# A change to a kernel

A Trainium2 kernel in Tile. Each change is traced through the code before it is run; then its result is given, and at the end why.

## The inputs

From the reference program:

~~~python
D_MODEL = 1024
BATCH = 1
SEQ = 512
DEPTH = 1
CTX_LEN = 256
GRID_W = 64
CHUNK = 64
EPS = 1e-6
GLA_HEADS = 4
GLA_DK = D_MODEL // 2
GLA_DV = D_MODEL
GLA_DK_HEAD = GLA_DK // GLA_HEADS
GLA_DV_HEAD = GLA_DV // GLA_HEADS
GLA_RANK = 16
GLA_TAU = 16.0
MLSTM_HEADS = 4
MLSTM_DK = D_MODEL // 2
MLSTM_DV = D_MODEL
MLSTM_DK_HEAD = MLSTM_DK // MLSTM_HEADS
MLSTM_DV_HEAD = MLSTM_DV // MLSTM_HEADS
MLSTM_CONV = 3
D_FF = -(-8 * D_MODEL // (3 * 256)) * 256
IN_SIZES = (GLA_DK, GLA_DK, GLA_DV, GLA_DV, 2 * GLA_RANK,
            MLSTM_DK, MLSTM_DK, MLSTM_DV, MLSTM_DV, 4 * MLSTM_HEADS,
            2 * D_MODEL)
N_IN = sum(IN_SIZES)
kernel_name = 'hybrid_gla_mlstm_prefix_dit_block'
_first_inputs = setup_inputs
_narrow_inputs = setup_inputs
~~~

The reference program's inputs, by name, type and shape:

~~~text
x: float32 [1, 512, 1024]
c: float32 [1, 1024]
ctx: float32 [1, 256, 1024]
c_ctx: float32 [1024]
w_ada: float32 [1, 1024, 6144]
b_ada: float32 [1, 6144]
norm1_g: float32 [1, 1024]
w_in: float32 [1, 1024, 8240]
gla_w_up: float32 [1, 2, 16, 512]
gla_b_dec: float32 [1, 2, 512]
gla_norm_g: float32 [1, 1024]
mlstm_conv_w: float32 [1, 3, 1024]
mlstm_conv_b: float32 [1, 1024]
mlstm_b_gate: float32 [1, 4, 4]
mlstm_norm_g: float32 [1, 1024]
w_br_gla: float32 [1, 1024, 1024]
w_br_mlstm: float32 [1, 1024, 1024]
w_out: float32 [1, 1024, 1024]
norm2_g: float32 [1, 1024]
w_ffn_in: float32 [1, 1024, 5632]
w_ffn_out: float32 [1, 2816, 1024]
final_g: float32 [1024]
~~~

## The kernel

This version passes the check below. Parts that the changes do not touch are left out, as marked.

~~~python
from contextlib import ExitStack
import numpy as np
import concourse.bass as bass
import concourse.tile as tile
from concourse import mybir
from concourse._compat import with_exitstack
F32 = mybir.dt.float32
F32R = mybir.dt.float32r
I32 = mybir.dt.int32
AF = mybir.ActivationFunctionType
ALU = mybir.AluOpType
PSUM = bass.MemoryType.PSUM
P = 128
D = 1024
SEQ = 512
CTX = 256
TOK = CTX + SEQ
NK = D // P
GRID_W = 64
ROWS = SEQ // GRID_W
CH = 128
NCH = TOK // CH
H = 4
DKH = 128
DVH = 256
TAU = 16.0
NFF = 22
EPS = 1e-6
# ... lines 29 to 34 stand in the diff
V_N1 = 48
V_N2 = 56
V_FIN = 64
V_GN = 72
V_MN = 80
V_CW = 88
V_CB = 112
# ... lines 42 to 46 left out
def block_kernel(ctx: ExitStack, tc: tile.TileContext, a, out):
    nc = tc.nc
    vec, act, pool, pe, sync = nc.vector, nc.scalar, nc.gpsimd, nc.tensor, nc.sync
    cst = ctx.enter_context(tc.tile_pool(name="cst", bufs=1))
    wp = ctx.enter_context(tc.tile_pool(name="wp", bufs=1))
    bp = ctx.enter_context(tc.tile_pool(name="bp", bufs=1))
    sp = ctx.enter_context(tc.tile_pool(name="sp", bufs=1))
    pp = ctx.enter_context(tc.tile_pool(name="pp", bufs=1, space=PSUM))
    def blk(name, dt=F32):
        return bp.tile([P, BLK], dt, name=name, tag="blk", bufs=28)
    def mid(name):
        return bp.tile([P, EW], F32, name=name, tag="mid", bufs=8)
    def tmp(name, dt=F32):
        return bp.tile([P, 516], dt, name=name, tag="tmp", bufs=7)
    def psm(name):
        return pp.tile([P, 512], F32, name=name, tag="mm", bufs=4)
    def psx(name):
        return pp.tile([P, 512], F32, name=name, tag="mx", bufs=4)
    def small(name, n, bufs=2):
        return sp.tile([P, n], F32, name=name, tag=name, bufs=bufs)
    def vc(i, n=1):
        return vcol[:, i:i + n]
    def interleave(main, fill, n_fill=1):
        gens = [main, fill]
        while gens:
            for g in list(gens):
                for _ in range(n_fill if g is fill else 1):
                    if next(g, StopIteration) is StopIteration:
                        gens.remove(g)
                        break
    def chain(*gens):
        for g in gens:
            yield from g
    def drain(*gens):
        for g in gens:
            for _ in g:
                pass
    xb, cb = [], []
    for i in range(4):
        t = blk(f"xb{i}")
        sync.dma_start(t[:, :1024], a["x"][:, 2 * i:2 * i + 2, :])
        xb.append(t)
    cc = cst.tile([P, NK, 2], F32, name="cc")
    act.dma_start(cc, a["cc"])
    vcol = cst.tile([P, NV], F32, name="vcol")
# ... lines 92 to 103 stand in the diff
    mnegr = cst.tile([P, 2, P], F32R, name="mnegr")
    sel = cst.tile([P, 8], F32R, name="sel")
    def xk(k):
        return xb[k // 2][:, (k % 2) * 512:(k % 2) * 512 + 512]
    def ck(k):
        return cb[k // 4][:, (k % 4) * 256:(k % 4) * 256 + 256]
    silc = cst.tile([P, NK, 2], F32, name="silc")
    act.activation(silc, cc, AF.Silu)
    def rsqrt(v, n, nm):
        y = small("rs_y" + nm, n)
        t = small("rs_t" + nm, n)
        vec.tensor_scalar(y.bitcast(I32), v.bitcast(I32), 1, None, op0=ALU.logical_shift_right)
        vec.tensor_scalar(y.bitcast(I32), y.bitcast(I32), -1, 0x5F3759DF, op0=ALU.mult, op1=ALU.add)
        for _ in range(3):
            vec.tensor_tensor(t, y, y, op=ALU.mult)
# ... lines 119 to 129 stand in the diff
            pe.matmul(ps[:, 2 * t:2 * t + 2], lhsT=acc[:, t * P:(t + 1) * P], rhs=ones[:, 0:2], start=True, stop=True)
        v = small("msq" + nm, nt)
        vec.tensor_scalar(v, ps.rearrange("p (t two) -> p t two", two=2)[:, :nt, 0], 1.0 / D, EPS,
                          op0=ALU.mult, op1=ALU.add)
        r = rsqrt(v, nt, nm)
        bc = psx("bc" + nm)
        dg = tmp("dg")
        for t in range(nt):
            s = slice(t * P, (t + 1) * P)
# ... lines 139 to 144 stand in the diff
        act.activation(hi, t, AF.Identity, bias=shift)
        vec.scalar_tensor_tensor(lo, t, shift, hi.bitcast(F32), op0=ALU.add, op1=ALU.subtract)
# ... lines 147 to 180 stand in the diff
    def ul(k, s=slice(0, 512)):
        return ub[k][:, slice(s.start + 512, s.stop + 512)]
    def uch(k, s=slice(0, 256)):
        o = (k % 2) * 512
        return ucb[k // 2][:, slice(o + s.start, o + s.stop)]
# ... lines 186 to 226 stand in the diff
    def proj(w, ps, lat=True):
        for k in range(NK):
            if lat:
                mm3(ps, w[0][:, k, :], w[1][:, k, :], uh(k), ul(k), k == 0, k == NK - 1)
            else:
                mm3(ps[:, :256], w[0][:, k, :], w[1][:, k, :], uch(k), ucl(k), k == 0, k == NK - 1)
    def v_loads(wsrc, gq):
        return [wtile(wsrc[gq, i], (P, 2, 512)) for i in range(4)]
    def v_alloc(aug, nm):
        w_ = 257 if aug else 256
        vb = [blk(f"v{nm}{i}") for i in range(3)]
        return [vb[c // 2][:, (c % 2) * 2 * w_:(c % 2 + 1) * 2 * w_].rearrange("p (h d) -> p h d", d=w_)
                for c in range(NCH)]
    def v_proj(ws, v, aug):
        for c in (0, 1, 2, 3, 4, 5):
            ps = psm("ps_v")
            for k in range(NK):
                w = ws[k // 2]
                wh, wl = w[0][:, k % 2, :], w[1][:, k % 2, :]
                if c < 2:
                    s = slice(c * CH, (c + 1) * CH)
                    h_, l_ = uch(k, s), ucl(k, s)
                else:
                    s = slice((c - 2) * CH, (c - 1) * CH)
                    h_, l_ = uh(k, s), ul(k, s)
                pe.matmul(ps, lhsT=h_, rhs=wh, start=(k == 0), stop=False)
                pe.matmul(ps, lhsT=h_, rhs=wl, start=False, stop=False)
                pe.matmul(ps, lhsT=l_, rhs=wh, start=False, stop=(k == NK - 1))
            pv = ps.rearrange("p (h d) -> p h d", d=256)
            act.copy(v[c][:, :, 0:256], pv)
# ... lines 257 to 287 stand in the diff
    def gla_decay(h):
        dhs = (h, 4 + h)
        tz = blk(f"tz{h}")
        tz2 = tmp(f"tz2{h}")
        tzv = {h: ((tz[:, 0:256], 0, 2), (tz[:, 256:768], 2, 6)),
               4 + h: ((tz[:, 768:1024], 0, 2), (tz2[:, 0:512], 2, 6))}
        for dh in dhs:
            e = mid(f"E{dh}")
            ev = e.rearrange("p (c t) -> p c t", t=CH + 1)
            et[dh] = (e, ev)
# ... lines 298 to 304 stand in the diff
                vec.tensor_scalar(ev[:, c0:c1, 0], pv[:, :, 0], 0.0, 0.0, op0=ALU.min, op1=ALU.max)
                vec.tensor_scalar(ev[:, c0:c1, 1:129], pv, bcol, 0.0, op0=ALU.add, op1=ALU.min)
        yield
        act.activation(tz[:, :1024], tz[:, :1024], AF.Exp, scale=-1.0)
        act.activation(tz2[:, :512], tz2[:, :512], AF.Exp, scale=-1.0)
        act.activation(tz[:, :1024], tz[:, :1024], AF.Ln, bias=1.0)
        act.activation(tz2[:, :512], tz2[:, :512], AF.Ln, bias=1.0)
        for dh in dhs:
            e, ev = et[dh]
            for t, c0, c1 in tzv[dh]:
                inc = ev[:, c0:c1, 1:129]
                vec.tensor_tensor(inc, inc, t.rearrange("p (c t) -> p c t", t=CH), op=ALU.subtract)
            vec.tensor_tensor_scan(e, rmask, e, 0.0, op0=ALU.mult, op1=ALU.add)
            vec.tensor_copy(e64[:, dh, :], ev[:, :, 64])
            vec.tensor_tensor(ev, ev, e64[:, dh, :].unsqueeze(2).to_broadcast([P, NCH, 129]), op=ALU.subtract)
            vec.tensor_tensor(gl[:, dh, 0:5], ev[:, 0:5, 128], e64[:, dh, 1:6], op=ALU.add)
            vec.tensor_tensor(gl[:, dh, 5:6], ev[:, 5:6, 128], e64[:, dh, 0:1], op=ALU.add)
        yield
        qt = blk(f"qd{h}")
        for d, dh in enumerate(dhs):
            ev = et[dh][1]
            sg = (1.0 if d == 0 else -1.0) / TAU
            o = 1 - d
            act.activation(gl[:, dh], gl[:, dh], AF.Exp, scale=1.0 / TAU)
            qd[dh] = qt[:, d * 512:(d + 1) * 512].rearrange("p (c t) -> p c t", t=CH)
            act.activation(qd[dh], ev[:, 2:6, o:o + CH], AF.Exp, scale=sg)
            kd[dh] = ev[:, :, o:o + CH]
            act.activation(kd[dh], kd[dh], AF.Exp, scale=-sg)
        yield
    def gla_qk(h):
        if h == 0:
            for d in range(2):
                vec.tensor_tensor(kd[4 * d], kd[4 * d], kb0[:, :TOK].rearrange("p (c t) -> p c t", t=CH), op=ALU.mult)
        else:
            w = wtile(a["wgk"][h])
            pk = psm("ps_k")
            proj(w, pk)
            for d in range(2):
                kk = kd[4 * d + h][:, 2:6]
                vec.tensor_tensor(kk, pk.rearrange("p (c t) -> p c t", t=CH), kk, op=ALU.mult)
            yield
            pkc = psm("ps_kc")
            proj(w, pkc, False)
            for d in range(2):
                kk = kd[4 * d + h][:, 0:2]
                vec.tensor_tensor(kk, pkc[:, :256].rearrange("p (c t) -> p c t", t=CH), kk, op=ALU.mult)
            yield
        w = wtile(a["wgq"][h])
        pq = psm("ps_q")
        proj(w, pq)
        for d in range(2):
            q_ = qd[4 * d + h]
            vec.scalar_tensor_tensor(q_, pq.rearrange("p (c t) -> p c t", t=CH), QSCALE, q_,
                                     op0=ALU.mult, op1=ALU.mult)
        yield
    def cbc(ap, n=NCH):
        return ap.unsqueeze(2).to_broadcast([ap.shape[0], n, CH])
# ... lines 362 to 364 left out
    rrb = blk("rrb", F32R)
    gcol = cst.tile([P, NCH, 8], F32, name="gcol")
    wkc = cst.tile([P, NCH, 8], F32, name="wkc")
    emq = cst.tile([P, 4, 8], F32, name="emq")
    decb = cst.tile([P, 8, NCH], F32, name="decb")
    c6 = cst.tile([64, 6, NCH], F32, name="c6")
    def rev(ap):
        return ap[:, ::-1]
# ... lines 373 to 379 stand in the diff
        vec.tensor_scalar(gi[R, :TOK], gi[R, :TOK], vcol[R, V_BI:V_BI + 1], None, op0=ALU.add)
        act.activation(tf[R, :TOK], tf[R, :TOK], AF.Exp, scale=-1.0)
        act.activation(tf[R, :TOK], tf[R, :TOK], AF.Ln, bias=1.0)
        bsum, lf = tf, gf
        vec.tensor_tensor(lf[R, :TOK], gf[R, :TOK], tf[R, :TOK], op=ALU.subtract)
        yield
        vec.tensor_tensor_scan(bsum[0:32, :TOK], rmf[0:32], lf[0:32, :TOK], 0.0, op0=ALU.mult, op1=ALU.add)
        vec.tensor_tensor_scan(rev(bsum[32:64, :TOK]), rev(rmf[32:64]), rev(lf[32:64, :TOK]), 0.0,
                               op0=ALU.mult, op1=ALU.add)
        rst = blk("rst")
        g = rst[R, :TOK]
        vec.tensor_tensor(g, gi[R, :TOK], bsum[R, :TOK], op=ALU.subtract)
        vec.tensor_scalar(rmf, rmf, -1.0, BIG, op0=ALU.add, op1=ALU.mult)
        gmx = gi
        vec.tensor_tensor_scan(gmx[0:32, :TOK], rmf[0:32], g[0:32], -BIG, op0=ALU.add, op1=ALU.max)
        vec.tensor_tensor_scan(rev(gmx[32:64, :TOK]), rev(rmf[32:64]), rev(rst[32:64, :TOK]), -BIG,
                               op0=ALU.add, op1=ALU.max)
        yield
        bl, gm, mn, mc, gla, dec = (c6[:, i, :] for i in range(6))
        bv = bsum[R, :TOK].rearrange("p (c t) -> p c t", t=CH)
        gv = gmx[R, :TOK].rearrange("p (c t) -> p c t", t=CH)
# ... lines 401 to 413 left out
        vec.tensor_tensor(gla, gm, mc, op=ALU.max)
        vec.tensor_tensor(dec, mc, gla, op=ALU.subtract)
        vec.tensor_tensor(gv, gv, cbc(mc), op=ALU.max)
# ... lines 417 to 425 left out
        raw = blk("rb")
# ... lines 427 to 447 left out
        ps = psx("ps_tq")
        for c in range(4):
            pe.transpose(ps[:, c * 64:(c + 1) * 64], nbg[R, c * CH:(c + 1) * CH], ident[R, R])
        for src, dst in rows8(ps[:, :256].rearrange("p (c r) -> p c r", r=64), 0):
            act.activation(emq[:, :, dst], src, AF.Exp)
        ps = psx("ps_dec")
# ... lines 454 to 465 left out
    def gla_mix(h0, gv, go):
# ... lines 467 to 484 left out
        ts = {dh: blk(f"T{dh}") for h in hs_ for dh in (h, 4 + h)}
        t0 = {h: tmp(f"T0_{h}") for h in hs_}
        prev = {}
# ... lines 488 to 535 left out
        vec.scalar_tensor_tensor(dst, t, scale, dst, op0=ALU.mult, op1=ALU.mult)
# ... lines 537 to 544 left out
        ps = psm("ps_mk")
# ... lines 546 to 548 left out
        ps = psm("ps_mkc")
# ... lines 550 to 556 left out
        ps = psm("ps_mq")
# ... lines 558 to 560 left out
    def mlstm_mix(h0, mv, mo):
        hs_ = (h0, h0 + 1)
        pm, qs = {}, {}
        for h in hs_:
            pss = psx("ps_S")
# ... lines 566 to 589 left out
        def keys(cs, dirs):
# ... lines 591 to 594 left out
            for dd in dirs:
                t = tmp("kw")
                for x in range(2):
                    d = dd if dd is not None else x
                    dst = t[:, :512].rearrange("p (h c t) -> p h c t", h=2, t=P)[:, :, x]
                    src = ps.rearrange("p (h c t) -> p h c t", h=2, t=P)[:, :, x]
# ... lines 601 to 606 left out
        prev, seen = {}, set()
# ... lines 608 to 659 left out
    def gate(wsrc, func, dst, perm):
        w = wtile(wsrc)
        ps = psm("ps_g")
        proj(w, ps)
        if perm:
            act.activation(r3(dst), rowmaj(ps), func)
        else:
            act.activation(dst, ps, func)
    def halves(n, nm):
        bl_ = [blk(f"{nm}{i}") for i in range((n + 1) // 2)]
        return [bl_[i // 2][:, (i % 2) * 512:(i % 2) * 512 + 512] for i in range(n)]
    def to_feat(o_pairs, gate_, v0, nm):
        ys = []
        for j in range(8):
            ps = psx("ps_t" + nm)
            for t in range(4):
                o = (t % 2) * 512 + (j % 4) * P
                pe.transpose(ps[:, t * P:(t + 1) * P], o_pairs[j // 4][t // 2][:, o:o + P], ident)
            y = tmp("yf")[:, :512]
            vec.scalar_tensor_tensor(y, ps, vc(v0 + j), gate_[j], op0=ALU.mult, op1=ALU.mult)
            yb_ = blk(f"y{nm}{j}", F32R)
            split(yb_[:, 0:512], yb_[:, 512:1024], y)
            ys.append((yb_[:, 0:512], yb_[:, 512:1024]))
# ... lines 683 to 696 stand in the diff
        for i, cp in enumerate((act.copy, vec.tensor_copy)):
            s = slice(512 * i, 512 * i + 512)
            cp(t[:, s].rearrange("p (c r) -> p c r", r=ROWS),
               ub[k][:, s].bitcast(F32).rearrange("p (r c) -> p c r", c=GRID_W))
        ucm.append(t)
    ub[:] = ucm
    go.append([blk(f"go1{i}") for i in range(2)])
    interleave(gla_mix(2, gv, go[1]), chain(mlstm_qk(0), mlstm_qk(1)))
    ws = v_loads(a["wmv"], 0)
    mv = v_alloc(True, "m0")
    drain(v_proj(ws, mv, True))
    mo = [[blk(f"mo0{i}") for i in range(2)]]
    interleave(mlstm_mix(0, mv, mo[0]), chain(mlstm_qk(2), mlstm_qk(3)))
    ws = v_loads(a["wmv"], 1)
    mv = v_alloc(True, "m1")
    drain(v_proj(ws, mv, True))
    mo.append([blk(f"mo1{i}") for i in range(2)])
    p3 = halves(8, "p3_")
    def p3_gen():
        for j in range(8):
            gate(a["wp3"][j], AF.Silu, p3[j], True)
            yield
# ... lines 719 to 725 stand in the diff
        for j in range(32):
            wr = blk("wr")[:, :D]
            sync.dma_start(wr, a["wada_b"][:, j, :])
            pool.tensor_tensor(wr, wr, crow, op=ALU.mult)
            act.activation(wr, wr, AF.Identity, accum_out=ada[:, j:j + 1])
            yield
    def mm_tile(w, ps, ys, s=slice(0, 512)):
        for k in range(NK):
            mm3(ps, w[0][:, k, :], w[1][:, k, :], ys[k][0][:, s], ys[k][1][:, s], k == 0, k == NK - 1)
    ya = halves(8, "ya_")
    def branch_a():
        for j in range(8):
            gate(a["wp10"][j], AF.Sigmoid, ya[j], True)
            w = wtile(a["wbg"][j])
            ps = psm("ps_br")
            mm_tile(w, ps, yg)
            vec.tensor_tensor(ya[j], ps, ya[j], op=ALU.mult)
            yield
    interleave(branch_a(), ada_rows(), 4)
    vec.tensor_tensor(ada, ada, vc(V_BADA + 16, 32), op=ALU.add)
    g1c, sh2c, sc2c, g2c = (ada[:, 8 * i:8 * i + 8] for i in range(4))
    a2c = cst.tile([P, 8], F32, name="a2c")
    vec.scalar_tensor_tensor(a2c, sc2c, 1.0, vc(V_N2, 8), op0=ALU.add, op1=ALU.mult)
# ... lines 749 to 752 left out
    yb = []
    for j in range(8):
        pb = tmp("p10b")[:, :512]
        gate(a["wp10"][8 + j], AF.Sigmoid, pb, False)
        w = wtile(a["wbm"][j])
        ps = psm("ps_br")
        mm_tile(w, ps, ym)
        vec.tensor_tensor(pb, ps, pb, op=ALU.mult)
        y = tmp("yf")[:, :512]
        vec.tensor_tensor(r3(y), rowmaj(pb), r3(ya[j]), op=ALU.add)
        t = blk(f"yb{j}", F32R)
# ... lines 764 to 798 stand in the diff
            t = blk(f"h{j}", F32R)
            return t[:, 0:512], t[:, 512:1024]
        if j < 20:
            return [bp.tile([P, EW], F32R, name=f"h{j}_{i}", tag="mid", bufs=8)[:, :512] for i in range(2)]
        return [tmp(f"h{j}_{i}", F32R)[:, :512] for i in range(2)]
    def swiglu(pa, pb, j, s):
        sl = tmp("sl")[:, s]
# ... lines 806 to 827 stand in the diff
        swiglu(pab[0], pab[1], j, slice(0, 512))
    def ffn_out(ps, ws, s):
# ... lines 830 to 853 stand in the diff
    f = np.float32
    def feat(v):
        return np.asarray(v).reshape(-1, P).T
    def tiles(w):
        k, n = w.shape
        return np.ascontiguousarray(w.reshape(k // P, P, n // P, P).transpose(2, 1, 0, 3))
    def vpieces(w):
        return np.ascontiguousarray(w.reshape(4, 2, P, 2, 512).transpose(3, 0, 2, 1, 4))
    w_in = np.asarray(w_in)[0]
    w_ada = np.asarray(w_ada)[0]
    r = {}
    r["x"] = np.ascontiguousarray(np.asarray(x)[0].T.reshape(NK, P, SEQ).transpose(1, 0, 2))
# ... lines 866 to 873 stand in the diff
    gcols = w_in[:, 6176:6192].reshape(D, 4, 4)
    lrg[:, 32:36], lrg[:, 36:40] = gcols[:, 0], gcols[:, 2]
    lrg[:, 64:68], lrg[:, 68:72] = gcols[:, 1], gcols[:, 3]
    r["lrg"] = tiles(lrg)[0]
    r["wgq"] = tiles(w_in[:, 0:512])
    r["wgk"] = tiles(w_in[:, 512:1024])
    r["wgv"] = vpieces(w_in[:, 1024:2048])
    r["wp3"] = tiles(w_in[:, 2048:3072])
    r["wmqk"] = tiles(w_in[:, 3104:4128])
    r["wmv"] = vpieces(w_in[:, 4128:5152])
    r["wp8"] = tiles(w_in[:, 5152:6176])
    r["wp10"] = tiles(w_in[:, 6192:8240])
    wup = np.zeros((3, 2, 16, 2, 4, P), f)
    for d in range(2):
        wup[:, d, :, d] = np.asarray(gla_w_up)[0, d].reshape(16, 4, P)
    r["wup"] = wup.reshape(96, 8, P)
    r["wbg"] = tiles(np.asarray(w_br_gla)[0])
    r["wbm"] = tiles(np.asarray(w_br_mlstm)[0])
    r["wo"] = tiles(np.asarray(w_out)[0])
    wfi = tiles(np.asarray(w_ffn_in)[0]).reshape(2, NFF, P, NK, P)
# ... lines 894 to 905 left out
    v[:, V_BDEC:V_BDEC + 8] = feat(np.asarray(gla_b_dec)[0].reshape(-1))
    bg = np.asarray(mlstm_b_gate)[0]
# ... lines 908 to 911 left out
    r["ident"] = np.eye(P, dtype=f)
    m, l = np.arange(P)[:, None], np.arange(P)[None, :]
    r["mneg"] = np.ascontiguousarray(np.stack([np.where(m <= l, 0, -BIG), np.where(m >= l, 0, -BIG)], 1).astype(f))
    mask = np.ones((P, NCH, CH + 1), f)
    mask[:, :, 0] = 0
    r["rmask"] = mask.reshape(P, EW)
    m2 = np.ones((64, NCH, CH), f)
    m2[:32, :, 0] = 0
    m2[32:, :, CH - 1] = 0
    r["rmask2"] = m2.reshape(64, TOK)
    s = np.zeros((P, 8), f)
    for dh in range(8):
# ... lines 924 to 929 stand in the diff
    from concourse.bass_utils import run_bass_kernel_spmd as _run
    lay = _layout(**inputs)
    nc = _bacc.Bacc("TRN2", target_bir_lowering=False, num_devices=1)
    arrays, aps = {}, {}
    for name, v in lay.items():
        arrays[f"in_{name}"] = v
        aps[name] = nc.dram_tensor(f"in_{name}", v.shape, mybir.dt.from_np(v.dtype), kind="ExternalInput").ap()
    out = nc.dram_tensor("out_0", (P, NK, SEQ), F32, kind="ExternalOutput").ap()
# ... lines 938 to 941 left out
    return np.ascontiguousarray(got.transpose(1, 0, 2).reshape(D, SEQ).T)[None]
~~~

## The check

Each version is built for the chip and then run in the instruction-level simulator with its race detector on. The run must end, and the outputs must be finite and agree with the reference within bounds. A version can fail by a data race, a semaphore race, a deadlock, NaN or inf, wrong values, a read of memory that it has not written, or a refusal by the build. The simulator fills memory that was never written with NaN and refuses most reads of bytes that still belong to an earlier tile. Tile gives a tile its slot at its first write; tiles of one tag take their slots in the order in which the code first writes them, while other ready work may be reordered; a deadlock over slots is found when the kernel is built. The race detector takes semaphore waits and drains, with what follows from them, as order. Queue order serves between TensorE's matmuls and transposes, except in the row-tile case below; on another engine it does not order a compute instruction's write after an earlier compute instruction's read, whatever the distance. It also counts as data races, when nothing orders them, two engines on one PSUM bank and 32-partition quadrant, reads included; two matmuls from different row tiles of one tiling mode into one bank and quadrant; and two Pool instructions in which different Q7 cores both read or both write the same 16 partitions, the cores being counted from each operand's start partition. A wait on an engine's compute instruction covers its earlier compute instructions. Most reads of SBUF or PSUM bytes last written under another tensor's name are refused, padding included.

## Change 1, to the kernel above

~~~diff
--- before.py
+++ after.py
@@ -29,6 +29,9 @@
 BIG = 1e30
 QSCALE = DKH ** -0.5
 BLK = 1032
+NRAW, NHI, NLO = 4, 4, 3
+NWU = 70
+FG = (1,)
 TCARGS = dict(schedule_with_timeline_sim=True)
 EW = NCH * (CH + 1)
 V_BADA = 0
@@ -92,12 +95,10 @@
     act.dma_start(vcol, a["vec"])
     ident = cst.tile([P, P], F32, name="ident")
     act.dma_start(ident, a["ident"])
-    mneg = tmp("mneg")[:, :256].rearrange("p (a b) -> p a b", a=2)
-    act.dma_start(mneg, a["mneg"])
     selw = small("selw", 8, 1)
     act.dma_start(selw, a["sel"])
-    rmask = cst.tile([P, EW], F32, name="rmask")
-    act.dma_start(rmask, a["rmask"])
+    comb = small("comb", 2, 1)
+    act.dma_start(comb[:4, :], a["comb"])
     ones = cst.tile([P, P], F32, name="ones")
     vec.memset(ones, 1.0)
     identr = cst.tile([P, P], F32R, name="identr")
@@ -119,11 +120,11 @@
             vec.scalar_tensor_tensor(t, t, -0.5, v, op0=ALU.mult, op1=ALU.mult)
             vec.scalar_tensor_tensor(y, t, 1.5, y, op0=ALU.add, op1=ALU.mult)
         return y
-    def sumsq_step(acc, ap, k):
+    def sumsq_step(acc, ap, k, eng=vec):
         sq = tmp("sq")[:, :ap.shape[1]] if k else acc
         act.activation(sq, ap, AF.Square)
         if k:
-            vec.tensor_tensor(acc, acc, sq, op=ALU.add)
+            eng.tensor_tensor(acc, acc, sq, op=ALU.add)
     def rms_bcast(acc, nt, nm):
         ps = psx("st" + nm)
         for t in range(nt):
@@ -139,6 +140,26 @@
             vec.tensor_scalar(dg[:, s], ident, r[:, t:t + 1], None, op0=ALU.mult)
             pe.matmul(bc[:, s], lhsT=ones, rhs=dg[:, s], start=True, stop=True)
         return bc
+    def rms_sum(acc, last):
+        st = psx("st")
+        for t in range(2):
+            for i, src in enumerate((acc, last)):
+                pe.matmul(st[:, 2 * t:2 * t + 2], lhsT=src[:, t * P:(t + 1) * P], rhs=ones[:, 0:2],
+                          start=i == 0, stop=i == 1)
+        return st
+    def rms_diag(st):
+        v = small("msqh", 2)
+        vec.tensor_scalar(v, st[:, :4].rearrange("p (t two) -> p t two", two=2)[:, :, 0], 1.0 / D, EPS,
+                          op0=ALU.mult, op1=ALU.add)
+        r = rsqrt(v, 2, "h2")
+        dg = small("dgh", 256, 1)
+        vec.tensor_tensor(dg.rearrange("p (t c) -> p t c", c=P), ident.unsqueeze(1).to_broadcast([P, 2, P]),
+                          r.unsqueeze(2).to_broadcast([P, 2, P]), op=ALU.mult)
+        return dg
+    def rms_bc(dg):
+        bc = psx("bc")
+        pe.matmul(bc[:, :256], lhsT=ones, rhs=dg, start=True, stop=True)
+        return bc[:, :256]
     def modulate(hi, lo, src, bc, scale, shift):
         t = tmp("ut")[:, :src.shape[1]]
         vec.scalar_tensor_tensor(t, src, scale, bc, op0=ALU.mult, op1=ALU.mult)
@@ -147,34 +168,71 @@
     def split(hi, lo, src):
         act.copy(hi, src)
         vec.tensor_tensor(lo, src, hi.bitcast(F32), op=ALU.subtract)
+    def wload(src, shape=(P, NK, P)):
+        raw = wp.tile(list(shape), F32, name="wraw", tag="wraw", bufs=NRAW)
+        sync.dma_start(raw[:, :src.shape[1]], src)
+        return raw, src.shape[1]
+    def wsplit(raw, n):
+        hi = wp.tile(list(raw.shape), F32R, name="whi", tag="whi", bufs=NHI)
+        lo = wp.tile(list(raw.shape), F32R, name="wlo", tag="wlo", bufs=NLO)
+        split(hi[:, :n], lo[:, :n], raw[:, :n])
+        return hi, lo
     def wtile(src, shape=(P, NK, P)):
-        n = shape[1]
-        raw = wp.tile(list(shape), F32, name="wraw", tag="wraw", bufs=2)
-        hi = wp.tile(list(shape), F32R, name="whi", tag="whi", bufs=4)
-        lo = wp.tile(list(shape), F32R, name="wlo", tag="wlo", bufs=4)
-        n = src.shape[1]
-        sync.dma_start(raw[:, :n], src)
-        split(hi[:, :n], lo[:, :n], raw[:, :n])
+        return wsplit(*wload(src, shape))
+    def wtile_blk(src):
+        raw = blk("wraw")[:, :1024].rearrange("p (k c) -> p k c", c=P)
+        sync.dma_start(raw, src)
+        hi = blk("whb", F32R)[:, :1024].rearrange("p (k c) -> p k c", c=P)
+        lo = blk("wlb", F32R)[:, :1024].rearrange("p (k c) -> p k c", c=P)
+        split(hi, lo, raw)
         return hi, lo
     def mm3(ps, wh, wl, xh, xl, first, last):
         pe.matmul(ps, lhsT=wh, rhs=xh, start=first, stop=False)
         pe.matmul(ps, lhsT=wh, rhs=xl, start=False, stop=False)
         pe.matmul(ps, lhsT=wl, rhs=xh, start=False, stop=last)
+    s4 = cst.tile([P, NK, 2, 2], F32, name="s4")
+    scr = cst.tile([P, NK, 4], F32R, name="scr")
+    act.copy(scr[:, :, 0:2], silc)
+    vec.tensor_tensor(scr[:, :, 2:4], silc, scr[:, :, 0:2].bitcast(F32), op=ALU.subtract)
     was = {}
-    def wa_load(k):
-        was[k] = [blk(f"wa{k}_{s}")[:, :1024].rearrange("p (k c) -> p k c", c=P) for s in range(2)]
-        for s in range(2):
-            sync.dma_start(was[k][s], a["wada_a"][k, :, s])
-    s4 = cst.tile([P, NK, 4], F32, name="s4")
-    def ada1(k):
+    def wa_load(g):
+        for c in range(4):
+            was[(g, c)] = blk(f"wa{g}{c}")[:, :1024].rearrange("p (k c) -> p k c", k=2)
+            sync.dma_start(was[(g, c)], a["wada_a"][g, :, 2 * c:2 * c + 2, :])
+    pas = {}
+    def ada1a(g):
         pa = psx("pa")
-        for s in range(2):
-            for j in range(NK):
-                pe.matmul(pa[:, 2 * s:2 * s + 2], lhsT=was[k][s][:, j, :], rhs=silc[:, j, :],
-                          start=(j == 0), stop=(j == NK - 1))
-        vec.tensor_scalar(s4[:, k, 0:2], pa[:, 0:2], vc(V_BADA + k), None, op0=ALU.add)
-        vec.tensor_scalar(s4[:, k, 2:4], pa[:, 2:4], vc(V_BADA + 8 + k), 1.0, op0=ALU.add, op1=ALU.add)
-        vec.tensor_scalar(s4[:, k, 2:4], s4[:, k, 2:4], vc(V_N1 + k), None, op0=ALU.mult)
+        pas[g] = pa
+        if g in FG:
+            for k in range(NK):
+                pe.matmul(pa[:2], lhsT=silc[:, k, :], rhs=was[(g, k // 2)][:, k % 2], start=(k == 0), stop=(k == NK - 1))
+            return
+        for c in range(4):
+            raw = was[(g, c)]
+            lo = [bp.tile([P, EW], F32R, name="alo", tag="mid", bufs=8)[:, :512] for _ in range(2)]
+            hi = [bp.tile([P, EW], F32R, name="ahi", tag="mid", bufs=8)[:, :512] for _ in range(2)]
+            for k in range(2):
+                act.copy(hi[k], raw[:, k])
+            for k in range(2):
+                (pool if g > 0 and c % 2 else vec).tensor_tensor(lo[k], raw[:, k], hi[k].bitcast(F32), op=ALU.subtract)
+                for w in (hi[k], lo[k]):
+                    pe.matmul(pa[:4], lhsT=scr[:, 2 * c + k, :], rhs=w,
+                              start=(c == 0 and k == 0 and w is hi[k]), stop=(c == 3 and k == 1 and w is not hi[k]))
+    def ada1b(g):
+        pa = pas.pop(g)
+        m = 2 if g in FG else 4
+        r4 = tmp("r4")[:m, :512]
+        act.copy(r4, pa[:m])
+        pt = psx("pt")
+        for i in range(4):
+            pe.matmul(pt[:, 2 * i:2 * i + 2], lhsT=r4[:, i * P:(i + 1) * P], rhs=comb[:m, :], start=True, stop=True)
+        for s_ in range(2):
+            vec.tensor_tensor(s4[:, 2 * g:2 * g + 2, s_, :],
+                              pt[:, 4 * s_:4 * s_ + 4].rearrange("p (k n) -> p k n", k=2),
+                              vc(V_BADA + 8 * s_ + 2 * g, 2).unsqueeze(2).to_broadcast([P, 2, 2]), op=ALU.add)
+        vec.scalar_tensor_tensor(s4[:, 2 * g:2 * g + 2, 1, :], s4[:, 2 * g:2 * g + 2, 1, :], 1.0,
+                                 vc(V_N1 + 2 * g, 2).unsqueeze(2).to_broadcast([P, 2, 2]),
+                                 op0=ALU.add, op1=ALU.mult)
     ub, ucb = [], []
     def uh(k, s=slice(0, 512)):
         return ub[k][:, s]
@@ -186,41 +244,90 @@
     def ucl(k, s=slice(0, 256)):
         o = (k % 2) * 512 + 256
         return ucb[k // 2][:, slice(o + s.start, o + s.stop)]
-    wa_load(0)
-    lrg = wtile(a["lrg"])
-    wa_load(1)
-    gk0 = wtile(a["wgk"][0])
     for i in range(2):
         t = blk(f"cb{i}")
         sync.dma_start(t[:, :1024], a["ctx"][:, 4 * i:4 * i + 4, :])
         cb.append(t)
-    for k in range(2, NK):
-        wa_load(k)
+    bcs = blk("bcs")
+    bcx, bcc = bcs[:, 0:512], bcs[:, 512:768]
+    wa_load(0)
+    lrg = wload(a["lrg"])
+    wa_load(1)
+    gk0 = wload(a["wgk"][0])
+    for g in range(2, 4):
+        wa_load(g)
+    wu = psm("wu")
+    for i in range(NWU):
+        pe.matmul(wu[:, :P], lhsT=ones, rhs=ones, start=True, stop=True)
     ax = tmp("accx")[:, :512]
     for k in range(NK):
         sumsq_step(ax, xk(k), k)
-    bcx = rms_bcast(ax, 4, "x")
-    ada1(0)
-    axc = tmp("accc")[:, :256]
-    for k in range(NK):
-        sumsq_step(axc, ck(k), k)
-    bcc = rms_bcast(axc, 2, "c")
-    ada1(1)
+    ada1a(0)
+    with tc.high_priority():
+        sqc = [tmp(f"sqc{i}")[:, :512] for i in range(4)]
+        for i in range(4):
+            act.activation(sqc[i], cb[i // 2][:, (i % 2) * 512:(i % 2) * 512 + 512], AF.Square)
+            if i:
+                vec.tensor_tensor(sqc[0], sqc[0], sqc[i], op=ALU.add)
+        vec.tensor_tensor(sqc[0][:, 0:256], sqc[0][:, 0:256], sqc[0][:, 256:512], op=ALU.add)
+    with tc.high_priority():
+        st = psx("st")
+        for t in range(6):
+            src = ax[:, t * P:(t + 1) * P] if t < 4 else sqc[0][:, (t - 4) * P:(t - 3) * P]
+            pe.matmul(st[:, 2 * t:2 * t + 2], lhsT=src, rhs=ones[:, 0:2], start=True, stop=True)
+        v = small("msq0", 6, 1)
+        vec.tensor_scalar(v, st.rearrange("p (t two) -> p t two", two=2)[:, :6, 0], 1.0 / D, EPS,
+                          op0=ALU.mult, op1=ALU.add)
+        r = rsqrt(v, 6, "0")
+        dgx = tmp("dgx")[:, :512].rearrange("p (t c) -> p t c", c=P)
+        dgc = tmp("dgc")[:, :256].rearrange("p (t c) -> p t c", c=P)
+        for dg, n, o, dst in ((dgx, 4, 0, bcx), (dgc, 2, 4, bcc)):
+            vec.tensor_tensor(dg, ident.unsqueeze(1).to_broadcast([P, n, P]),
+                              r[:, o:o + n].unsqueeze(2).to_broadcast([P, n, P]), op=ALU.mult)
+            ps = psx("bc")
+            pe.matmul(ps[:, :n * P], lhsT=ones, rhs=dg.rearrange("p t c -> p (t c)"), start=True, stop=True)
+            act.copy(dst, ps[:, :n * P])
+    lrg, gk0 = wsplit(*lrg), wsplit(*gk0)
+    ada1b(0)
     ps_lr, ps_lrc = psm("ps_lr"), psm("ps_lrc")
     ps_k0, ps_k0c = psm("ps_k0"), psm("ps_k0c")
-    for k in range(NK):
+    def u_lat(k):
         ub.append(blk(f"u{k}", F32R))
-        if k % 2 == 0:
-            ucb.append(blk(f"uc{k}", F32R))
-        modulate(uh(k), ul(k), xk(k), bcx, s4[:, k, 2:3], s4[:, k, 0:1])
-        modulate(uch(k), ucl(k), ck(k), bcc[:, :256], s4[:, k, 3:4], s4[:, k, 1:2])
-        if k + 2 < NK:
-            ada1(k + 2)
+        modulate(uh(k), ul(k), xk(k), bcx, s4[:, k, 1, 0:1], s4[:, k, 0, 0:1])
+    def g0_lat(k):
         f, l = k == 0, k == NK - 1
         mm3(ps_lr[:96, :], lrg[0][:, k, :96], lrg[1][:, k, :96], uh(k), ul(k), f, l)
         mm3(ps_k0, gk0[0][:, k, :], gk0[1][:, k, :], uh(k), ul(k), f, l)
+    def u_ctx(k):
+        if k % 2 == 0:
+            ucb.append(blk(f"uc{k}", F32R))
+        modulate(uch(k), ucl(k), ck(k), bcc, s4[:, k, 1, 1:2], s4[:, k, 0, 1:2])
+    def g0_ctx(k):
+        f, l = k == 0, k == NK - 1
         mm3(ps_lrc[:96, :256], lrg[0][:, k, :96], lrg[1][:, k, :96], uch(k), ucl(k), f, l)
         mm3(ps_k0c[:, :256], gk0[0][:, k, :], gk0[1][:, k, :], uch(k), ucl(k), f, l)
+    for g in range(4):
+        u_lat(2 * g)
+        u_lat(2 * g + 1)
+        if g < 3:
+            ada1a(g + 1)
+            ada1b(g + 1)
+        g0_lat(2 * g)
+        g0_lat(2 * g + 1)
+        u_ctx(2 * g)
+        u_ctx(2 * g + 1)
+        g0_ctx(2 * g)
+        g0_ctx(2 * g + 1)
+        if g == 2:
+                wupw = blk("wupw")[:, :1024].rearrange("p (k c) -> p k c", c=P)
+                sync.dma_start(wupw[:96], a["wup"])
+                wup = blk("wup", F32R)[:96, :1024].rearrange("p (k c) -> p k c", c=P)
+                act.copy(wup, wupw[:96])
+                vec.tensor_tensor(wup[64:96], wupw[64:96], wup[64:96].bitcast(F32), op=ALU.subtract)
+    mneg = tmp("mneg")[:, :256].rearrange("p (a b) -> p a b", a=2)
+    sync.dma_start(mneg, a["mneg"])
+    rmask = cst.tile([P, EW], F32, name="rmask")
+    sync.dma_start(rmask, a["rmask"])
     act.copy(identr, ident)
     act.copy(mnegr, mneg)
     act.copy(sel, selw)
@@ -257,31 +364,30 @@
             if aug:
                 vec.tensor_scalar(v[c][:, :, 256:257], pv[:, :, 0:1], 1.0, 1.0, op0=ALU.min, op1=ALU.max)
             yield
-    wupw = blk("wupw")[:, :1024].rearrange("p (k c) -> p k c", c=P)
-    act.dma_start(wupw[:96], a["wup"])
-    wup = blk("wup", F32R)[:96, :1024].rearrange("p (k c) -> p k c", c=P)
-    act.copy(wup, wupw[:96])
-    vec.tensor_tensor(wup[64:96], wupw[64:96], wup[64:96].bitcast(F32), op=ALU.subtract)
     lrs = blk("lrs", F32R)
     gi = blk("gi")
     gf = blk("gf")
-    for ps, off, n in ((ps_lrc, 0, 256), (ps_lr, 256, 512)):
+    kb0 = blk("kb0")
+    for ps, off, n in ((ps_lr, 256, 512), (ps_lrc, 0, 256)):
         s = slice(off, off + n)
         act.copy(lrs[0:32, s], ps[0:32, :n])
-        vec.tensor_copy(lrs[64:96, s], ps[0:32, :n])
+        act.copy(lrs[64:96, s], ps[0:32, :n])
         vec.tensor_tensor(lrs[32:64, s], ps[0:32, :n], lrs[0:32, s].bitcast(F32), op=ALU.subtract)
-        for g, r0 in ((gf, 64), (gi, 32)):
-            src = ps[r0:r0 + 32, :n]
-            if n == 512:
-                src = src.rearrange("p (r c) -> p c r", c=GRID_W)
-            for d in range(2):
-                dst = g[32 * d:32 * d + 32, s]
-                if n == 512:
-                    dst = dst.rearrange("p (c r) -> p c r", r=ROWS)
-                (act.copy if d else vec.tensor_copy)(dst, src)
-    kb0 = blk("kb0")
     act.copy(kb0[:, CTX:TOK], ps_k0)
     act.copy(kb0[:, 0:CTX], ps_k0c[:, :256])
+    def gate_rows():
+        for ps, off, n in ((ps_lr, 256, 512), (ps_lrc, 0, 256)):
+            s = slice(off, off + n)
+            for g, r0 in ((gf, 64), (gi, 32)):
+                src = ps[r0:r0 + 32, :n]
+                if n == 512:
+                    src = src.rearrange("p (r c) -> p c r", c=GRID_W)
+                for d in range(2):
+                    dst = g[32 * d:32 * d + 32, s]
+                    if n == 512:
+                        dst = dst.rearrange("p (c r) -> p c r", r=ROWS)
+                    (act.copy if d else vec.tensor_copy)(dst, src)
+        yield
     e64 = cst.tile([P, 8, NCH], F32, name="e64")
     gl = cst.tile([P, 8, NCH], F32, name="gl")
     et, qd, kd = {}, {}, {}
@@ -298,7 +404,7 @@
             bcol = vc(V_BDEC + dh)
             for t, c0, c1 in tzv[dh]:
                 n = (c1 - c0) * CH
-                ps = psm("ps_z")
+                ps = (psx if h < 2 else psm)("ps_z")
                 pe.matmul(ps[:, :n], lhsT=wup[:, dh, :], rhs=lrs[:96, c0 * CH:c1 * CH], start=True, stop=True)
                 act.activation(t, ps[:, :n], AF.Abs, bias=bcol)
                 pv = ps[:, :n].rearrange("p (c t) -> p c t", t=CH)
@@ -373,7 +479,7 @@
     def mlstm_rows():
         R = slice(0, 64)
         rmf = blk("rmf")[R, :TOK]
-        act.dma_start(rmf, a["rmask2"])
+        sync.dma_start(rmf, a["rmask2"])
         tf = blk("tf")
         act.activation(tf[R, :TOK], gf[R, :TOK], AF.Abs, bias=vcol[R, V_BF:V_BF + 1])
         vec.tensor_scalar(gf[R, :TOK], gf[R, :TOK], vcol[R, V_BF:V_BF + 1], 0.0, op0=ALU.add, op1=ALU.min)
@@ -683,14 +789,13 @@
         return ys
     ws = v_loads(a["wgv"], 0)
     gv = v_alloc(False, "g0")
-    drain(gla_decay(0))
-    interleave(v_proj(ws, gv, False), chain(gla_decay(1), mlstm_rows(), gla_decay(2)), 2)
+    interleave(chain(gla_decay(0), gate_rows(), gla_decay(1)), v_proj(ws, gv, False))
     drain(gla_qk(0), gla_qk(1))
     go = [[blk(f"go{p_}{i}") for i in range(2)] for p_ in range(1)]
-    interleave(gla_mix(0, gv, go[0]), chain(gla_qk(2), gla_decay(3), gla_qk(3)))
+    interleave(gla_mix(0, gv, go[0]), chain(gla_decay(2), gla_qk(2), gla_decay(3), gla_qk(3)))
     ws = v_loads(a["wgv"], 1)
     gv = v_alloc(False, "g1")
-    drain(v_proj(ws, gv, False))
+    interleave(v_proj(ws, gv, False), mlstm_rows())
     ucm = []
     for k in range(NK):
         t = blk(f"ucm{k}", F32R)
@@ -719,7 +824,7 @@
     interleave(mlstm_mix(2, mv, mo[1]), p3_gen())
     yg = to_feat(go, p3, V_GN, "g")
     crow = blk("crow")[:, :D]
-    act.dma_start(crow, a["crow"].partition_broadcast(P))
+    sync.dma_start(crow, a["crow"].partition_broadcast(P))
     act.activation(crow, crow, AF.Silu)
     ada = cst.tile([P, 32], F32, name="ada")
     def ada_rows():
@@ -764,35 +869,21 @@
         split(t[:, 0:512], t[:, 512:1024], y)
         yb.append((t[:, 0:512], t[:, 512:1024]))
     A, B = slice(0, 256), slice(256, 512)
-    x1 = []
+    x1, x1t = [], []
     for i in range(4):
         t = blk(f"x1_{i}")
+        x1t.append(t)
         sync.dma_start(t[:, :1024], a["x"][:, 2 * i:2 * i + 2, :])
         x1 += [t[:, 0:512], t[:, 512:1024]]
     def resid(ps, j, s, gcol_):
         vec.scalar_tensor_tensor(x1[j][:, s], ps, gcol_[:, j:j + 1], x1[j][:, s], op0=ALU.mult, op1=ALU.add)
+    wff = [wtile_blk(a["wfi"][i]) for i in range(4)]
     for j in range(4):
         w = wtile(a["wo"][j])
         ps = psm("ps_wo")
         mm_tile(w, ps, yb)
         resid(ps, j, slice(0, 512), g1c)
     ww = [wtile(a["wo"][j]) for j in range(4, 8)]
-    u2 = []
-    for s in (A, B):
-        acc = tmp("acc2")[:, :256]
-        for j in range(4):
-            sumsq_step(acc, x1[j][:, s], j)
-        for j in range(4, 8):
-            ps = psm("ps_wo")
-            mm_tile(ww[j - 4], ps[:, :256], yb, s)
-            resid(ps[:, :256], j, s, g1c)
-            sumsq_step(acc, x1[j][:, s], j)
-        bc2 = rms_bcast(acc, 2, "c")
-        for k in range(NK):
-            if s is A:
-                t = blk(f"u2_{k}", F32R)
-                u2.append((t[:, 0:512], t[:, 512:1024]))
-            modulate(u2[k][0][:, s], u2[k][1][:, s], x1[k][:, s], bc2[:, :256], a2c[:, k:k + 1], sh2c[:, k:k + 1])
     hs = []
     def h_alloc(j):
         if j < 16:
@@ -806,22 +897,91 @@
         act.activation(sl, pa, AF.Silu)
         vec.tensor_tensor(sl, sl, pb, op=ALU.mult)
         split(hs[j][0][:, s], hs[j][1][:, s], sl)
-    ww = [wtile(a["wfi"][i]) for i in range(4)]
-    for s in (A, B):
+    junk = small("junk", 1, 1)
+    act.activation(junk, ones[:, 0:1], AF.Silu)
+    u2 = []
+    MAN = {mybir.EngineType.PE, mybir.EngineType.DVE, mybir.EngineType.Activation}
+    def wo_half(j, s, acc, k0=0, k1=NK, ps=None):
+        ps = ps if ps is not None else psm("ps_wo")
+        for k in range(k0, k1):
+            mm3(ps[:, :256], ww[j - 4][0][:, k, :], ww[j - 4][1][:, k, :], yb[k][0][:, s], yb[k][1][:, s],
+                k == 0, k == NK - 1)
+        if k1 == NK:
+            resid(ps[:, :256], j, s, g1c)
+            sq = tmp("sq")[:, :256]
+            act.activation(sq, x1[j][:, s], AF.Square)
+            if j < 7:
+                vec.tensor_tensor(acc, acc, sq, op=ALU.add)
+            return sq
+        return ps
+    def mod2_t(k, s, bc):
+        t = tmp("ut")[:, :256]
+        vec.scalar_tensor_tensor(t, x1[k][:, s], a2c[:, k:k + 1], bc, op0=ALU.mult, op1=ALU.mult)
+        act.activation(u2[k][0][:, s], t, AF.Identity, bias=sh2c[:, k:k + 1])
+        return t
+    def mod2_lo(k, s, t):
+        vec.scalar_tensor_tensor(u2[k][1][:, s], t, sh2c[:, k:k + 1], u2[k][0][:, s].bitcast(F32),
+                                 op0=ALU.add, op1=ALU.subtract)
+    def mod2(s, bc):
+        prev = []
+        for k in range(NK):
+            prev.append((k, s, mod2_t(k, s, bc)))
+            if k >= 2:
+                mod2_lo(*prev.pop(0))
+            yield
+        for q in prev:
+            mod2_lo(*q)
+        yield
+    def steps(g, n):
+        for _ in range(n):
+            next(g, None)
+    def ff_k(pss, ts, k, s):
+        for ps, w in zip(pss, ts):
+            mm3(ps[:, :256], w[0][:, k, :], w[1][:, k, :], u2[k][0][:, s], u2[k][1][:, s], k == 0, k == NK - 1)
+    for k in range(NK):
+        t = blk(f"u2_{k}", F32R)
+        u2.append((t[:, 0:512], t[:, 512:1024]))
+    accs = [tmp(f"acc2{i}")[:, :256] for i in range(2)]
+    for i, s in enumerate((A, B)):
+        for j in range(4):
+            sumsq_step(accs[i], x1[j][:, s], j)
+    with tc.manual_schedule(engines=MAN):
+        for j in range(4, 8):
+            last = wo_half(j, A, accs[0])
+        ps = wo_half(4, B, accs[1], 0, 3)
+        st = rms_sum(accs[0], last)
+        dg = rms_diag(st)
+        wo_half(4, B, accs[1], 3, NK, ps)
+        wo_half(5, B, accs[1])
+        m = mod2(A, rms_bc(dg))
+        steps(m, 4)
+        wo_half(6, B, accs[1])
+        steps(m, 1)
+        last = wo_half(7, B, accs[1])
+        drain(m)
+        pss = [psm("ps_f") for _ in range(4)]
+        ff_k(pss, wff, 0, A)
+        st = rms_sum(accs[1], last)
+        dg = rms_diag(st)
+        for k in range(1, 4):
+            ff_k(pss, wff, k, A)
+        drain(mod2(B, rms_bc(dg)))
+        for k in range(4, NK):
+            ff_k(pss, wff, k, A)
+        hs += [h_alloc(0), h_alloc(1)]
         for j in range(2):
-            if s is A:
-                hs.append(h_alloc(j))
-            pab = []
-            for i in range(2):
-                ps = psm("ps_f")
-                mm_tile(ww[2 * j + i], ps[:, :256], u2, s)
-                pab.append(ps[:, :256])
-            swiglu(pab[0], pab[1], j, s)
+            swiglu(pss[2 * j][:, :256], pss[2 * j + 1][:, :256], j, A)
+        wnext = [wtile(a["wfi"][i]) for i in range(4, 8)]
+        for j, pf in enumerate((psx, psm)):
+            pss = [pf("ps_f") for _ in range(2)]
+            for k in range(NK):
+                ff_k(pss, wff[2 * j:2 * j + 2], k, B)
+            swiglu(pss[0][:, :256], pss[1][:, :256], j, B)
     for j in range(2, NFF):
         hs.append(h_alloc(j))
         pab = []
         for i in range(2):
-            w = wtile(a["wfi"][2 * j + i])
+            w = wnext.pop(0) if wnext else wtile(a["wfi"][2 * j + i])
             ps = psm("ps_f")
             mm_tile(w, ps, u2)
             pab.append(ps)
@@ -830,24 +990,46 @@
         for k in range(NFF):
             w = ws[k // 8]
             mm3(ps, w[0][:, k % 8, :], w[1][:, k % 8, :], hs[k][0][:, s], hs[k][1][:, s], k == 0, k == NFF - 1)
+    acc3 = blk("acc3")[:, :512]
     for j in range(8):
         ws = [wtile(a["wfo"][j, :, k0:k0 + n, :]) for k0, n in ((0, 8), (8, 8), (16, 6))]
         if j < 7:
             ps = psm("ps_fo")
             ffn_out(ps, ws, slice(0, 512))
             resid(ps, j, slice(0, 512), g2c)
-    for s in (A, B):
-        acc = tmp("acc3")[:, :256]
-        for j in range(7):
-            sumsq_step(acc, x1[j][:, s], j)
+            sq = blk("sq3")[:, :512] if j else acc3
+            act.activation(sq, x1[j], AF.Square)
+            if j:
+                vec.tensor_tensor(acc3, acc3, sq, op=ALU.add)
+            vec.tensor_scalar(x1[j], x1[j], vc(V_FIN + j), None, op0=ALU.mult)
+    def fo7(ps, s, k0, k1):
+        for k in range(k0, k1):
+            w = ws[k // 8]
+            mm3(ps[:, :256], w[0][:, k % 8, :], w[1][:, k % 8, :], hs[k][0][:, s], hs[k][1][:, s], k == 0, k == NFF - 1)
+        if k1 == NFF:
+            resid(ps[:, :256], 7, s, g2c)
+            last = blk("sq3")[:, :256]
+            act.activation(last, x1[7][:, s], AF.Square)
+            return last
+    def fin(s, bc):
+        vec.tensor_scalar(x1[7][:, s], x1[7][:, s], vc(V_FIN + 7), None, op0=ALU.mult)
+        for i in range(4):
+            o = x1t[i][:, :1024].rearrange("p (k t) -> p k t", k=2)[:, :, s]
+            vec.tensor_tensor(o, o, bc.unsqueeze(1).to_broadcast([P, 2, 256]), op=ALU.mult)
+            (sync if i % 2 else act).dma_start(out[:, 2 * i:2 * i + 2, s], o)
+    with tc.manual_schedule(engines=MAN):
         ps = psm("ps_fo")
-        ffn_out(ps[:, :256], ws, s)
-        resid(ps[:, :256], 7, s, g2c)
-        sumsq_step(acc, x1[7][:, s], 7)
-        bc3 = rms_bcast(acc, 2, "c")
-        for k in range(NK):
-            vec.scalar_tensor_tensor(x1[k][:, s], x1[k][:, s], vc(V_FIN + k), bc3[:, :256], op0=ALU.mult, op1=ALU.mult)
-            (sync if k % 2 else act).dma_start(out[:, k, s], x1[k][:, s])
+        last = fo7(ps, A, 0, NFF)
+        ps = psm("ps_fo")
+        fo7(ps, B, 0, 4)
+        st = rms_sum(acc3[:, A], last)
+        dg = rms_diag(st)
+        fo7(ps, B, 4, 14)
+        bc = rms_bc(dg)
+        fin(A, bc)
+        last = fo7(ps, B, 14, NFF)
+        bc = rms_bc(rms_diag(rms_sum(acc3[:, B], last)))
+        fin(B, bc)
 def _layout(x, c, ctx, c_ctx, w_ada, b_ada, norm1_g, w_in, gla_w_up, gla_b_dec, gla_norm_g,
             mlstm_conv_w, mlstm_conv_b, mlstm_b_gate, mlstm_norm_g, w_br_gla, w_br_mlstm, w_out,
             norm2_g, w_ffn_in, w_ffn_out, final_g):
@@ -866,8 +1048,8 @@
     r["ctx"] = np.ascontiguousarray(np.asarray(ctx)[0].T.reshape(NK, P, CTX).transpose(1, 0, 2))
     r["cc"] = np.ascontiguousarray(np.stack([feat(np.asarray(c)[0]), feat(c_ctx)], axis=-1))
     r["crow"] = np.ascontiguousarray(np.asarray(c)[0])
-    wa = tiles(w_ada[:, :2048]).reshape(2, 8, P, NK, P)
-    r["wada_a"] = np.ascontiguousarray(wa.transpose(1, 2, 0, 3, 4))
+    wa = w_ada[:, :2048].reshape(NK, P, 2, 4, 256)
+    r["wada_a"] = np.ascontiguousarray(wa.transpose(3, 1, 0, 2, 4)).reshape(4, P, NK, 512)
     r["wada_b"] = np.ascontiguousarray(w_ada[:, 2048:].T.reshape(32, P, D).transpose(1, 0, 2))
     lrg = np.zeros((D, P), f)
     lrg[:, 0:32] = w_in[:, 3072:3104]
@@ -924,6 +1106,7 @@
         row = (dh // 4) * 32 + dh
         s[row, dh], s[64 + row, dh] = 1, 1
     r["sel"] = s
+    r["comb"] = np.array([[1, 0], [0, 1], [1, 0], [0, 1]], f)
     return r
 def kernel(**inputs):
     import concourse.bacc as _bacc
~~~

### Trace

1. The hunks in order:
 - Constants: `NRAW, NHI, NLO = 4, 4, 3` size the tags `wraw`, `whi`, `wlo` (before: 2, 4, 4). `NWU` and `FG` are new.
 - Loads: `comb` is added; `mneg` and `rmask` move later, onto sync.
 - Helpers: `rms_sum`, `rms_diag`, `rms_bc` use tag `mx` and `dgh`; `wtile` is split into `wload` and `wsplit`; `wtile_blk` uses tag `blk`.
 - Adaptation part: `wa_load`, `ada1a`, `ada1b`, `s4` as [P, NK, 2, 2], `scr`, tiles of tag `mid`.
 - Startup: `bcs`, warm-up matmuls, `sqc`, `dgx`, `dgc`, latent and context loops, `wup` inside `g == 2`.
 - Gate rows become a generator; `ps_z` takes tag `mx` for h < 2; interleaving is rearranged.
 - Tail: `x1t`, `wff` in `blk`, manual scheduling around norm 2 and the first FFN tiles, `acc3` and `sq3` in `blk`, the final norm split.
 - Layout: `wada_a` becomes (4, P, NK, 512), and `comb` is new.

2. Shapes of the adaptation part. `w_ada[:, :2048].reshape(NK, P, 2, 4, 256)` transposed by (3,1,0,2,4) gives [g, p, k, s, 256], so the 512 columns are shift then scale for chunks 2g and 2g+1. `scr` holds hi_x, hi_c, lo_x, lo_c, hence `pa[:4]` has those four rows. `comb` = [[1,0],[0,1],[1,0],[0,1]] adds rows 0 and 2, and 1 and 3. For g = 1 in `FG`, `pa[:2]` has two rows and `comb[:2]` is the identity. `pt[:, 2i:2i+2]` for i = 0..3 is (s, k) in order, matching `pt[:, 4*s_:4*s_+4]`. `start=True` on each pair clears bits, not data, so finished columns survive. Values agree with the old `(scale + b + 1) * n1`.

3. Is `comb` written over what is read? The DMA fills `comb[:4, :]`, and reads are `comb[:m, :]` with m ≤ 4. `r4[:m]` is copied before use. All written.

4. Mid slots in `ada1a`. Each c takes two `alo` and two `ahi`, four of eight slots. First writes occur as hi then lo, and the matmuls release them. c = 0 and c = 1 fill eight; c = 2 follows the matmuls of c = 0. The pool subtract takes SBUF operands only, which suits GpSimd. This closes.

5. Tmp slots at start: `accx`, a passing `sq`, `sqc0..3`, `dgx`, `dgc`. `accx` plus four `sqc` plus two `dg` is seven of seven, and `sq` is released by its add. No cycle.

6. Blk slots at start: 4 xb + 2 cb + 1 bcs + 16 wa = 23. u0, u1 bring 25. `ada1a(1)` needs no blk, `uc0` brings 26 less the four tiles of g = 0. The later trips release four and add three. Within 28.

7. PSUM early: `mm` holds `wu`, then `ps_lr`, `ps_lrc`, `ps_k0`, `ps_k0c`; the last takes the slot of `wu`, whose matmuls end. These four stay live until `gate_rows` for the first two. `gla_decay(0)` uses `psx` for `ps_z`, so it does not wait on `mm`. `v_proj` uses `psm`; `ps_k0` slots free through `kb0` copies. No cycle there.

8. Space, roughly per partition: blk 28·1032·4 = 115584; mid 8·774·4 = 24768; tmp 7·516·4 = 14448; weights (4+4+3)·4096 = 45056. The sum is 199856 against about 212992, leaving 13136 for `cst` (about 8 KB as printed) and the small tiles (`dgh` 1024 and little ones). Some small names stand in omitted lines, so the total cannot be formed exactly; nothing printed exceeds it.

9. Now the reduced `wlo`. Does any place hold more than three `wtile` results? `v_loads` makes four pairs: `return [wtile(wsrc[gq, i], (P, 2, 512)) for i in range(4)]`. In `v_proj`, chunk c = 0 reads `ws[0]` to `ws[3]`, k = 0..7, and c = 1 reads `ws[0]` again. `wlo` slots: ws[0], ws[1], ws[2] take all three. ws[3].lo needs a release of ws[0].lo, whose last reader is in c = 5. The reader in c = 0, k = 6, `pe.matmul(ps, lhsT=h_, rhs=wl, ...)`, needs ws[3].lo.

10. Could free reordering escape step 9? Chunk c = 5's use of ws[0].lo lies in the sixth `ps_v`. `psm` has four banks, and `ps_v` tiles are first written in code order. The fifth and sixth need banks from c = 0 and c = 1. Bank c = 0 is released only after `act.copy(v[c]..., pv)`, which reads a finished `ps`, and finishing c = 0 needs ws[3].lo. So c = 4 and c = 5 cannot start: the chain is ws[3].lo → release of ws[0].lo → c = 5 → a bank of c = 0 or 1 → ws[3].lo. That is a closed cycle regardless of priority. The old version had four `wlo` slots and closed it.

11. Is there a tile-size or shape escape? (P, 2, 512) and (P, NK, P) are both 4096 bytes per partition under one tag `wlo`, `bufs=NLO`. The slot count is 3 for both, and nothing else takes these lo tiles. No escape.

12. The same fault recurs: `ww = [wtile(a["wo"][j]) for j in range(4, 8)]` holds four, and `wo_half(7, A, ...)` reads ww[3] lo before `wo_half(4, B, ...)` makes its last read of ww[0] lo; the order there is fixed by `manual_schedule` on PE. In `ffn_out` only three are live, which fits.

13. Remaining places: `wnext` also makes four, of which the first is consumed by the loop after the block, whose PE work can free a slot. The final norm reads `acc3[:, A]`, `last`, and `x1t` tiles written before; DMA out follows the multiply by Tile's dependencies.

14. Weighing: startup arithmetic, operands and written bytes hold. The `wlo` cycle in the first `v_proj` follows from three slots, four live tiles and four PSUM banks, on every schedule, and the second at `ww` backs it. The build would be expected to find the slot deadlock before any simulation. Forecast: deadlock.

Verdict before the run: it deadlocks (chance of passing: 4 in 100).

### Result

The version deadlocked.

~~~text
DeadlockException: Deadlock detected!
Tile wlo_711 (needed by I-713, InstTensorTensor from kernel.py::170) is waiting for a slot of tag 'wlo' (without tag= or offset=, a tile's tag is its name) of pool 'wp' (bufs=3); all of that tag's slots are held by wlo_693, wlo_699, wlo_705.
Tile wraw_1234 (needed by I-1235, InstDMACopy from kernel.py::173) is waiting for a slot of tag 'wraw' (without tag= or offset=, a tile's tag is its name) of pool 'wp' (bufs=4); all of that tag's slots are held by wraw_1014, wraw_1074, wraw_708, wraw_981.
Tile whi_983 (needed by I-985, InstTensorCopy from kernel.py::169) is waiting for a slot of tag 'whi' (without tag= or offset=, a tile's tag is its name) of pool 'wp' (bufs=4); all of that tag's slots are held by whi_692, whi_698, whi_704, whi_710.
Tile ps_v_818 (needed by I-819, InstMatmult from kernel.py::359) is waiting for a slot of tag 'mm' of pool 'pp' (bufs=4); all of that tag's slots are held by ps_lr_345, ps_lrc_346, ps_v_741, ps_v_785.
If the tiles on a line above must be live at the same time, raise bufs= for their tag or give some of them another tag.
  line 1121, in kernel: with tile.TileContext(nc, **TCARGS) as tc:
~~~

## Trying a fix

Steps 9 and 10 found it: `wlo_711`, the fourth `lo` of `v_loads`, waits while `wlo_693`, `wlo_699` and `wlo_705` hold `bufs=3`; the other waits follow. A fourth slot also cures step 12's `ww`. One `wraw` slot pays its 4096 bytes.

~~~diff
--- before.py
+++ after.py
@@ -30,5 +30,5 @@
 QSCALE = DKH ** -0.5
 BLK = 1032
-NRAW, NHI, NLO = 4, 4, 3
+NRAW, NHI, NLO = 3, 4, 4
 NWU = 70
 FG = (1,)
~~~

Four `wlo` slots hold the whole of `v_loads`, and later all of `ww`, so the first chunk can finish. Three `wraw` slots suffice: only `lrg` and `gk0` wait loaded, and every other raw tile is released by its own split. The weight pool keeps eleven tiles of 4096 bytes, so space does not grow. Left are faults that the deadlock hid, likeliest in `blk`, whose count reaches 28 with `wff` and `u2`, or in the manually scheduled tail. Chance of passing: 82 in 100.

The patched version passed the check.

The run confirms that four `wlo` slots end the deadlock, that three `wraw` slots suffice and that the pools still fit; the patched version was not run on a chip. The patch cures the fault. It goes back to the four `wlo` slots of the version before the change, and a raw load now takes one of three `wraw` slots, so it can wait for a split that it would not have waited for with four. The feared `blk` and tail faults did not show.

## Why change 1 failed

The deciding rule is that a tile takes its slot at its first write, as the check's description says, and keeps it until its last use; the message shows all three `wlo` slots still held. Every chunk of `v_proj` reads all four weight pairs, and the four `mm` banks cannot hold all six chunks open, so as many lo slots as pairs are needed. Before the change, `wtile` gave tag `wlo` `bufs=4`, one for each pair, which protected `v_loads` and `ww` alike.

On a chip. The build stops while the instructions are being ordered, so no program exists and nothing reaches a chip.

The trace in hindsight. Steps 9 and 10 decided it, with the tag and the cycle that the message bears out.

Step 10, "The fifth and sixth need banks from c = 0 and c = 1", is false here: two banks are still with `ps_lr` and `ps_lrc`, so the third `ps_v` already waits. Chunk 5 is blocked either way.

Step 6, "release four and add three", is false for g = 2, which adds five with `wupw` and `wup`, and for g = 3, which releases no `wa` tile. The patched version passed with this part unchanged.

Step 12's second fault, four `ww` tiles, follows if `manual_schedule` keeps the TensorE work in the written order, and was not run alone; the patched version's four `wlo` slots remove it. Step 13's view of `wnext` rested on a guess about ordering around `manual_schedule`.

To carry over. When a change lowers `bufs` for a tag, count for each caller how many tiles of that tag must be live before the first can be released, and see whether the first tile's last reader must wait for the blocked tile's own reader, through a PSUM bank or another slot that it holds or through a fixed order on the engine.
